# A change to a kernel

A Trainium2 kernel in Tile for eight cores. Each change is traced through the code before it is run; then its result is given, and at the end why.

## The inputs

From the reference program:

~~~python
D_MODEL = 1024
BATCH = 1
SEQ = 1024
DEPTH = 1
CHUNK = 64
N_META = 16
Q_BLOCK = 128
EPS = 1e-6
NEG_INF = -1e30
ROPE_BASE = 10000.0
FOX_HEADS = 8
FOX_HEAD_DIM = D_MODEL // (2 * FOX_HEADS)
FOX_WIDTH = FOX_HEADS * FOX_HEAD_DIM
MLA_HEADS = 8
MLA_NOPE_DIM = 64
MLA_ROPE_DIM = 32
MLA_V_DIM = D_MODEL // (2 * MLA_HEADS)
MLA_Q_RANK = D_MODEL // 4
MLA_KV_RANK = D_MODEL // 8
MLA_QK_DIM = MLA_NOPE_DIM + MLA_ROPE_DIM
MLA_WIDTH = MLA_HEADS * MLA_V_DIM
D_MIX = FOX_WIDTH + MLA_WIDTH
IN_SPLITS = (FOX_WIDTH, FOX_WIDTH, FOX_WIDTH, FOX_HEADS, FOX_WIDTH,
             MLA_Q_RANK, MLA_KV_RANK, MLA_ROPE_DIM, MLA_WIDTH)
D_IN = sum(IN_SPLITS)
kernel_name = "hybrid_fox_mla_parallel_heads"
_drawn_inputs = setup_float32
def setup_float32(seed: int = 0) -> dict:
    key = jax.random.key(0)
    ks = jax.random.split(key, 14)
    n = jax.random.normal
    f32 = jnp.float32
    return {
        "x": n(ks[0], (BATCH, SEQ, D_MODEL), f32),
        "meta": n(ks[1], (N_META, D_MODEL), f32),
        "norm_pre": 1.0 + 0.05 * n(ks[2], (DEPTH, D_MODEL), f32),
        "norm_post": 1.0 + 0.05 * n(ks[3], (DEPTH, D_MODEL), f32),
        "w_in": n(ks[4], (DEPTH, D_MODEL, D_IN), f32) * D_MODEL ** -0.5,
        "b_f": 2.0 + 0.5 * n(ks[5], (DEPTH, FOX_HEADS), f32),
        "q_norm": 1.0 + 0.05 * n(ks[6], (DEPTH, MLA_Q_RANK), f32),
        "w_uq": n(ks[7], (DEPTH, MLA_Q_RANK, MLA_HEADS * MLA_QK_DIM), f32) * MLA_Q_RANK ** -0.5,
        "kv_norm": 1.0 + 0.05 * n(ks[8], (DEPTH, MLA_KV_RANK), f32),
        "w_ukv": n(ks[9], (DEPTH, MLA_KV_RANK, MLA_HEADS * (MLA_NOPE_DIM + MLA_V_DIM)), f32) * MLA_KV_RANK ** -0.5,
        "w_out": n(ks[10], (DEPTH, D_MIX, D_MODEL), f32) * D_MIX ** -0.5,
    }
def setup_float32(seed=0):
    import zlib
    import numpy as np
    out = dict(_drawn_inputs(seed))
    spreads = {}
    factors = {'q_norm': 5.054, 'kv_norm': 3.14}
    for name, (base, spread) in spreads.items():
        noise = np.random.default_rng([zlib.crc32(name.encode()), seed]).standard_normal(out[name].shape)
        drawn = base * np.exp(spread * noise) if base else spread * noise
        out[name] = __import__('jax').numpy.asarray(drawn.astype(out[name].dtype))
    for name, factor in factors.items():
        out[name] = (out[name] * factor).astype(out[name].dtype)
    return out
def setup_inputs():
    return {k: jnp.asarray(v).astype(jnp.bfloat16) for k, v in setup_float32(0).items()}
~~~

## The kernel

This version passes the check below.

~~~python
import numpy as np
import ml_dtypes
from concourse import mybir
import concourse.bass as bass
from concourse.masks import make_identity
from concourse.libnrt import PhysicalAddress
from concourse import replica_groups as rgs
BF = mybir.dt.bfloat16
F32 = mybir.dt.float32
A = mybir.AluOpType
AF = mybir.ActivationFunctionType
X = mybir.AxisListType.X
PSUM = bass.MemoryType.PSUM
NEG = -1e30
EPS = 1e-6
def input_shard_spec():
    return {}
def _consts():
    p = np.arange(128)
    bf = ml_dtypes.bfloat16
    triS = np.where(p[None, :] > p[:, None], NEG, 0.0)
    triT = triS.T
    mlaS = np.where((p[None, :] >= 64) & (p[:, None] < 64), NEG, 0.0)
    mlaT = mlaS.T
    upper = (p[:, None] <= p[None, :])
    group = ((p[:, None] % 32) == (p[None, :] % 32))
    metacol = (p < 16)[:, None]
    cb = np.concatenate([triS, triT, mlaS, mlaT, upper, group, metacol], axis=1).astype(bf)
    pos = np.concatenate([np.arange(1024) + 16, np.minimum(p, 15)]).astype(np.float32)
    inv = np.float32(10000.0) ** (-np.arange(0, 32, 2, dtype=np.float32) / np.float32(32))
    ang = pos[:, None] * inv[None, :].astype(np.float32)
    rope = np.concatenate([np.cos(ang), np.sin(ang)], axis=1).astype(np.float32)
    return cb, rope
def kernel(tc, ins, outs):
    nc = tc.nc
    cb_np, rope_np = _consts()
    ALL = [list(range(8))]
    x = ins["x"][0]
    w_in = ins["w_in"][0].rearrange("(k p) c -> p k c", p=128)
    nc.scalar.preload_act_table_set("natural_log_exp_and_others")
    with tc.tile_pool(name="sb", bufs=1) as pool, \
            tc.tile_pool(name="rot", bufs=3) as rot, \
            tc.tile_pool(name="pp", bufs=1, space=PSUM) as pp, \
            tc.manual_schedule():
        def bank(tag, bufs, dt=F32, n=512):
            return pp.tile([128, n], dt, name=tag, tag=tag, bufs=bufs)
        def col(ap, n):
            return ap.rearrange("p (k o) -> p k o", o=1).broadcast_to([128, ap.shape[1], n])
        junkw = pool.tile([128, 512], BF, name="junkw")
        nc.vector.memset(junkw[:].bitcast(F32), 0.0)
        xT = pool.tile([128, 8, 1024], BF, name="xT")
        xTm = pool.tile([128, 8, 128], BF, name="xTm")
        g8 = pool.tile([8, 128], BF, name="g8")
        nc.sync.dma_start(out=g8[:], in_=ins["norm_pre"][0].rearrange("(k p) -> k p", p=128))
        def load_x(t0, t1):
            nc.sync.dma_start_transpose(out=xT[:, :, 128 * t0:128 * t1], in_=x[128 * t0:128 * t1, :])
        load_x(0, 1)
        ident_t = pool.tile([128, 128], BF, name="ident")
        make_identity(nc, ident_t[:])
        ident = ident_t[:]
        apid = nc.scalar.partition_id()
        dpid = nc.vector.partition_id()
        gpid = nc.gpsimd.partition_id()
        wqk_raw = pool.tile([128, 8, 128], BF, name="wqk_raw")
        wn_raw = pool.tile([128, 8, 193], BF, name="wn_raw")
        def load_w(eng, i, dst, off, n=64):
            eng.dma_start(out=dst, in_=w_in[:, :, bass.ds(i * n + off, n)])
        load_w(nc.scalar, apid, wqk_raw[:, :, 0:64], 0)
        load_w(nc.scalar, apid, wqk_raw[:, :, 64:128], 512)
        load_w(nc.scalar, apid, wn_raw[:, :, 0:64], 1024)
        load_x(1, 2)
        pid = nc.sync.partition_id()
        load_w(nc.gpsimd, gpid, wn_raw[:, :, 64:65], 1536, 1)
        load_x(2, 3)
        load_x(3, 4)
        nc.vector.memset(xTm[:].bitcast(F32), 0.0)
        nc.sync.dma_start_transpose(out=xTm[:, :, 0:16], in_=ins["meta"][:, :])
        load_x(4, 6)
        load_x(6, 8)
        wlat = pool.tile([128, 8, 416], BF, name="wlat")
        nc.sync.dma_start(out=wlat[:], in_=w_in[:, :, 2056:2472])
        cb_d = nc.inline_tensor(cb_np)
        cb = pool.tile([128, 769], BF, name="cb")
        nc.sync.dma_start(out=cb[:], in_=cb_d[:, :])
        triS, triT, mlaS, mlaT = (cb[:, 128 * n:128 * n + 128] for n in range(4))
        bfb = pool.tile([128, 1], BF, name="bfb")
        nc.sync.dma_start(out=bfb[:], in_=ins["b_f"][0:1, bass.ds(pid, 1)].partition_broadcast(128))
        norms = pool.tile([128, 3], BF, name="norms")
        nc.sync.dma_start(out=norms[:, 0:2], in_=ins["q_norm"][0].rearrange("(k p) -> p k", p=128))
        nc.sync.dma_start(out=norms[:, 2:3], in_=ins["kv_norm"][0].rearrange("(k p) -> p k", p=128))
        rope_d = nc.inline_tensor(rope_np)
        rope_own = pool.tile([128, 32], F32, name="rope_own")
        nc.sync.dma_start(out=rope_own[:], in_=rope_d[bass.ds(pid * 128, 128), :])
        rope_meta = pool.tile([128, 32], F32, name="rope_meta")
        nc.sync.dma_start(out=rope_meta[:], in_=rope_d[1024:1152, :])
        wuq = pool.tile([128, 2, 768], BF, name="wuq")
        nc.sync.dma_start(out=wuq[:], in_=ins["w_uq"][0].rearrange("(k p) c -> p k c", p=128))
        wukv = pool.tile([128, 1024], BF, name="wukv")
        nc.sync.dma_start(out=wukv[:], in_=ins["w_ukv"][0])
        load_w(nc.sync, pid, wn_raw[:, :, 65:129], 1544)
        load_w(nc.sync, pid, wn_raw[:, :, 129:193], 2472)
        wukv_own = pool.tile([128, 128], BF, name="wukv_own")
        nc.sync.dma_start(out=wukv_own[:], in_=ins["w_ukv"][0][:, bass.ds(pid * 128, 128)])
        wout = pool.tile([128, 8, 1024], BF, name="wout")
        gpost = pool.tile([128, 256], BF, name="gpost")
        xres = pool.tile([128, 4, 256], BF, name="xres")
        def late_loads():
            for n in range(2):
                nc.sync.dma_start(out=wout[64 * n:64 * n + 64, :, :],
                                  in_=ins["w_out"][0][512 * n:512 * n + 512, :].rearrange("(r p) c -> p r c", p=64))
            xv = x.rearrange("(q t) d -> t q d", q=4)
            for g in range(4):
                nc.sync.dma_start(out=gpost[32 * g:32 * g + 32, :],
                                  in_=ins["norm_post"][0, 256 * g:256 * g + 256].partition_broadcast(32))
                nc.sync.dma_start(out=xres[32 * g:32 * g + 32, :, :],
                                  in_=xv[bass.ds(pid * 32, 32), :, 256 * g:256 * g + 256])
        eps = pool.tile([128, 1], F32, name="eps")
        nc.vector.memset(eps[:], EPS)
        onec = pool.tile([128, 1], BF, name="onec")
        nc.vector.memset(onec[:], 1.0)
        one32 = pool.tile([128, 1], F32, name="one32")
        nc.vector.memset(one32[:], 1.0)
        ones9 = pool.tile([128, 9], F32, name="ones9")
        nc.vector.memset(ones9[:], 1.0)
        gps0 = pp.tile([128, 8], BF, name="gps0", tag="C", bufs=1)
        nc.tensor.transpose(gps0[:], g8[:], ident_t[0:8, 0:8])
        gpre = pool.tile([128, 8], BF, name="gpre")
        nc.vector.tensor_copy(gpre[:], gps0[:])
        metaG = pool.tile([128, 8, 128], BF, name="metaG")
        pay = pool.tile([128, 8, 322], BF, name="pay")
        qT = pool.tile([128, 1024], BF, name="qT")
        kT = pool.tile([128, 1152], BF, name="kT")
        nc.gpsimd.memset(qT[64:128, :].bitcast(F32), 0.0)
        nc.gpsimd.memset(kT[64:128, :].bitcast(F32), 0.0)
        nc.gpsimd.memset(qT[64:67, :], 1.0)
        nc.gpsimd.memset(kT[96:97, 0:1040], 1.0)
        V = pool.tile([128, 9, 65], BF, name="V")
        nc.gpsimd.memset(V[:, 0:8, 64:65], 1.0)
        ones32 = pool.tile([128, 128], F32, name="ones32")
        nc.gpsimd.memset(ones32[:], 1.0)
        ones32 = ones32[:]
        mcol = {}
        for h in ("fox", "mla"):
            mcol[h] = pool.tile([128, 8, 3], F32, name=f"mcol_{h}")
            nc.gpsimd.memset(mcol[h][:], -3e38)
        kn = pool.tile([128, 8, 97], BF, name="kn")
        nc.gpsimd.memset(kn[:, :, 96:97], 1.0)
        nc.gpsimd.tensor_tensor(metaG[:], xTm[:], col(gpre[:], 128), A.mult)
        nc.gpsimd.memset(pay[:].bitcast(F32), 0.0)
        nc.gpsimd.memset(pay[:, :, 320:321], 1.0)
        ygs_t = [pool.tile([128, 8, 256], BF, name=f"yg{p}") for p in range(4)]
        for yg in ygs_t:
            nc.gpsimd.memset(yg[:].bitcast(F32), 0.0)
        upper_t = pool.tile([128, 257], F32, name="upper_t")
        upper, group, mcolmask = upper_t[:, 0:128], upper_t[:, 128:256], upper_t[:, 256:257]
        knm = pool.tile([128, 97], BF, name="knm")
        Vm = pool.tile([128, 65], BF, name="Vm")
        kTm = pool.tile([128, 128], BF, name="kTm")
        nc.gpsimd.memset(kTm[:].bitcast(F32), 0.0)
        norm32 = pool.tile([128, 3], F32, name="norm32")
        bf32 = pool.tile([128, 1], F32, name="bf32")
        negm = pool.tile([128, 9], F32, name="negm")
        nc.gpsimd.memset(negm[:, 1:9], -1.0)
        def late_setup():
            nc.gpsimd.tensor_copy(upper_t[:], cb[:, 512:769])
            for dst in (V[:, 8, 64:65], knm[:, 96:97], Vm[:, 64:65]):
                nc.gpsimd.tensor_copy(dst, mcolmask)
            nc.gpsimd.tensor_copy(norm32[:], norms[:])
            nc.gpsimd.tensor_copy(bf32[:], bfb[:])
            nc.gpsimd.tensor_scalar(negm[:, 0:1], mcolmask, -1.0, None, A.mult)
        wn = pool.tile([128, 8, 193], BF, name="wn")
        wqk = pool.tile([128, 8, 128], BF, name="wqk")
        nc.vector.scalar_tensor_tensor(wqk[:, :, 0:64], wqk_raw[:, :, 0:64], 0.125, col(gpre[:], 64), A.mult, A.mult)
        nc.vector.tensor_tensor(wqk[:, :, 64:128], wqk_raw[:, :, 64:128], col(gpre[:], 64), A.mult)
        def fold_wn(c0, c1):
            nc.vector.tensor_tensor(wn[:, :, c0:c1], wn_raw[:, :, c0:c1], col(gpre[:], c1 - c0), A.mult)
        def warm(n, w=512):
            ps = bank("B", 2)
            for _ in range(n):
                nc.tensor.matmul(ps[:, 0:w], lhsT=junkw[:, 0:128], rhs=junkw[:, 0:w], start=True, stop=True)
        r = pool.tile([128, 9], F32, name="r")
        rh = pool.tile([128, 9], BF, name="rh")
        rl = pool.tile([128, 9], BF, name="rl")
        z = pool.tile([128, 9], F32, name="z")
        rbs = pool.tile([128, 1152], F32, name="rbs")
        ssall = bank("O", 2)
        def blk(t):
            return xTm[:] if t == 8 else xT[:, :, 128 * t:128 * t + 128]
        def rstd(dst, src, n):
            nc.scalar.activation(dst, src, AF.Ln, bias=eps[:], scale=1.0 / n)
            nc.scalar.activation(dst, dst, AF.Exp, scale=-0.5)
        sqs, qkb, natb = {}, {}, {}
        def square(t, dve=False):
            sqs[t] = rot.tile([128, 8, 128], BF, name="sq", tag="sq", bufs=6)
            if dve:
                nc.vector.tensor_tensor(sqs[t][:], blk(t), blk(t), A.mult)
            else:
                nc.scalar.activation(sqs[t][:], blk(t), AF.Square)
        def qk_mm(t):
            if t % 2 == 0:
                qkb[t] = bank("A", 3)
            ps, src = qkb[t - t % 2], blk(t)
            for k in range(8):
                nc.tensor.matmul(ps[:, 128 * (t % 2):128 * (t % 2) + 128], lhsT=wqk[:, k, :], rhs=src[:, k, :],
                                 start=(k == 0), stop=(k == 7))
        def ss_mm(t):
            for k in range(8):
                nc.tensor.matmul(ssall[:, t:t + 1], lhsT=sqs[t][:, k, :], rhs=onec[:], start=(k == 0), stop=(k == 7))
        def r_of(t0, n):
            rr = r[:, t0:t0 + n]
            rstd(rr, ssall[:, t0:t0 + n], 1024)
            nc.vector.tensor_copy(rh[:, t0:t0 + n], rr)
            nc.vector.tensor_tensor(rl[:, t0:t0 + n], rr, rh[:, t0:t0 + n], A.subtract)
        nv = {}
        def natv(t):
            half, u = (1, t - 4) if t >= 4 else (0, t)
            if half not in nv:
                nv[half] = bank("B", 2)
            src = blk(t)
            for k in range(8):
                nc.tensor.matmul(nv[half][:, 65 * u:65 * u + 65], lhsT=src[:, k, :], rhs=wn[:, k, 0:65],
                                 start=(k == 0), stop=(k == 7))
        gb = {}
        def natg(t):
            if t % 4 == 0:
                gb[t // 4] = bank("A", 3)
            src, o = blk(t), 128 * (t % 4)
            for k in range(8):
                nc.tensor.matmul(gb[t // 4][:, o:o + 128], lhsT=src[:, k, :], rhs=wn[:, k, 65:193],
                                 start=(k == 0), stop=(k == 7))
        def evac_g(h):
            nc.vector.tensor_tensor(gates[h][:], gb[h][:].rearrange("p (b c) -> p b c", b=4),
                                    col(r[:, 4 * h:4 * h + 4], 128), A.mult)
        def rb_mm(t0, n):
            rb = bank("C", 1)
            for u in range(n):
                j = t0 + u
                o = rb[:, 128 * u:128 * u + 128]
                nc.tensor.matmul(o, lhsT=rh[:, j:j + 1].to_broadcast([128, 128]), rhs=ident, start=True, stop=False)
                nc.tensor.matmul(o, lhsT=rl[:, j:j + 1].to_broadcast([128, 128]), rhs=ident, start=False, stop=True)
            nc.scalar.copy(rbs[:, 128 * t0:128 * (t0 + n)], rb[:, 0:128 * n])
        def evac_z(half):
            t0, n = (4, 5) if half else (0, 4)
            src = nv[half][:, 0:65 * n].rearrange("p (b c) -> p b c", b=n)
            nc.vector.tensor_tensor(z[:, 1 + t0:5 + t0], src[:, 0:4, 64], r[:, t0:t0 + 4], A.mult)
            if half:
                nc.vector.tensor_tensor(z[:, 0:1], src[:, 4, 64:65], r[:, 8:9], A.mult)
        def evac_v(half):
            t0, n = (4, 5) if half else (0, 4)
            src = nv[half][:, 0:65 * n].rearrange("p (b c) -> p b c", b=n)
            nc.vector.tensor_tensor(V[:, t0:t0 + n, 0:64], src[:, :, 0:64], col(r[:, t0:t0 + n], 64), A.mult)
        def evac_qk(t0, n):
            c0, w = 128 * t0, 128 * n
            if t0 < 8:
                nc.vector.tensor_tensor(qT[0:64, c0:c0 + w], qkb[t0][0:64, 0:w], rbs[0:64, c0:c0 + w], A.mult)
            nc.vector.tensor_tensor(kT[0:64, c0:c0 + w], qkb[t0][64:128, 0:w], rbs[64:128, c0:c0 + w], A.mult)
        gates = [pool.tile([128, 4, 128], F32, name=f"gates{h}") for h in range(2)]
        gE = [pool.tile([128, 4, 128], F32, name=f"gE{h}") for h in range(2)]
        gs = [pool.tile([128, 4, 128], BF, name=f"gs{h}") for h in range(2)]
        def silu_a(h):
            nc.gpsimd.tensor_scalar(gE[h][:], gates[h][:], -1.0, 80.0, A.mult, A.min)
        def silu_b(h):
            nc.scalar.activation(gE[h][:], gE[h][:], AF.Exp)
            nc.gpsimd.tensor_scalar(gE[h][:], gE[h][:], 1.0, None, A.add)
        def silu_c(h):
            nc.vector.reciprocal(gE[h][:], gE[h][:])
            nc.gpsimd.tensor_tensor(gs[h][:], gates[h][:], gE[h][:], A.mult)
        nz = pool.tile([128, 9], F32, name="nz")
        lf = pool.tile([128, 9], F32, name="lf")
        pre = pool.tile([128, 9], F32, name="pre")
        ncum = pool.tile([128, 9], F32, name="ncum")
        n3 = pool.tile([128, 9, 3], BF, name="n3")
        def logf():
            nc.vector.tensor_scalar(z[:], z[:], bf32[:, 0:1], None, A.add)
            nc.vector.scalar_tensor_tensor(nz[:], z[:], -1.0, z[:], A.mult, A.min)
            nc.scalar.activation(nz[:], nz[:], AF.Exp)
            nc.scalar.activation(nz[:], nz[:], AF.Ln, bias=one32[:])
            nc.vector.scalar_tensor_tensor(lf[:], z[:], 0.0, nz[:], A.min, A.subtract)
            nc.vector.tensor_tensor(lf[:, 0:1], lf[:, 0:1], mcolmask, A.mult)
            nc.vector.memset(pre[:, 0:1], 0.0)
            nc.vector.tensor_tensor_scan(pre[:, 1:9], ones9[:, 0:8], lf[:, 0:8], 0.0, A.mult, A.add)
        def cum_mm():
          cps = bank("C", 1)
          nc.tensor.matmul(cps[:, 0:9], lhsT=upper, rhs=lf[:], start=True, stop=False)
          nc.tensor.matmul(cps[:, 0:9], lhsT=ones32, rhs=pre[:], start=False, stop=True)
          return cps
        def cum_parts(cps):
          nc.vector.tensor_tensor(n3[:, :, 0], cps[:, 0:9], negm[:], A.mult)
          nc.vector.tensor_tensor(ncum[:], cps[:, 0:9], negm[:], A.mult)
          nc.vector.tensor_tensor(n3[:, :, 1], ncum[:], n3[:, :, 0], A.subtract)
          nc.vector.tensor_tensor(ncum[:], ncum[:], n3[:, :, 0], A.subtract)
          nc.vector.tensor_tensor(n3[:, :, 2], ncum[:], n3[:, :, 1], A.subtract)
        def cum_rows(c):
            tiles = range(4 * c, min(9, 4 * c + 4))
            cr = bank("B", 2) if c < 2 else bank("C", 1)
            for u, j in enumerate(tiles):
                src = 0 if j == 8 else j + 1
                nc.tensor.matmul(cr[0:3, 128 * u:128 * u + 128], lhsT=n3[:, src, :], rhs=ident, start=True, stop=True)
            nn = 128 * len(tiles)
            if c == 1:
                nc.vector.tensor_copy(kT[64:67, 512 * c:512 * c + nn], cr[0:3, 0:nn])
            else:
                nc.scalar.copy(kT[64:67, 512 * c:512 * c + nn], cr[0:3, 0:nn])
        ownG = pool.tile([128, 8, 128], BF, name="ownG")
        rown = pool.tile([128, 1], F32, name="rown")
        qn = pool.tile([128, 8, 96], BF, name="qn")
        rp = pool.tile([128, 8, 64], F32, name="rp")
        e = pool.tile([128, 8, 322], BF, name="e")
        ems_t = [pool.tile([128, 8, 32], BF, name=f"em{p}") for p in range(4)]
        chan = {}
        yos = []
        def send(dst, src, **kw):
            cc, sems = chan["cc"], chan["sems"]
            sem = sems.pop(0)
            inc = cc.remote_dma_broadcast_einops(dst, src, remote_sem=sem, **kw)
            cc.wait_inc(sem, inc, acquire=[dst])
        def rope(dst, src, tab, nh, scl, eng=None):
            eng = eng or nc.vector
            c = tab[:, 0:16].rearrange("p (o f) -> p o f", o=1).broadcast_to([128, nh, 16])
            s = tab[:, 16:32].rearrange("p (o f) -> p o f", o=1).broadcast_to([128, nh, 16])
            tmp = rot.tile([128, nh, 64], F32, name="rp", tag=f"rp{nh}", bufs=2)
            for o, (xs, t) in enumerate((((0, 16), c), ((16, 32), s), ((0, 16), s), ((16, 32), c))):
                if scl is None:
                    eng.tensor_tensor(tmp[:, :, 16 * o:16 * o + 16], src[:, :, xs[0]:xs[1]], t, A.mult)
                else:
                    eng.scalar_tensor_tensor(tmp[:, :, 16 * o:16 * o + 16], src[:, :, xs[0]:xs[1]], scl, t, A.mult, A.mult)
            eng.tensor_tensor(dst[:, :, 0:16], tmp[:, :, 0:16], tmp[:, :, 16:32], A.subtract)
            eng.tensor_tensor(dst[:, :, 16:32], tmp[:, :, 32:48], tmp[:, :, 48:64], A.add)
        latb = {}
        ro, rm = rown[:], r[:, 8:9]
        cl = pool.tile([128, 416], BF, name="cl")
        clm = pool.tile([128, 160], BF, name="clm")
        junk = pool.tile([128, 256], F32, name="junk")
        s2 = pool.tile([128, 3], F32, name="s2")
        rs2 = pool.tile([128, 3], F32, name="rs2")
        cT = pool.tile([128, 512], BF, name="cT")
        kr1 = pool.tile([128, 1, 32], BF, name="kr1")
        qr = pool.tile([128, 8, 32], F32, name="qr")
        def lat_mm():
            nc.vector.tensor_copy(rown[:], r[:, bass.ds(dpid, 1)])
            lat = bank("A", 3)
            for k in range(8):
                nc.tensor.matmul(lat[:, 0:416], lhsT=ownG[:, k, :], rhs=wlat[:, k, :], start=(k == 0), stop=(k == 7))
            return lat
        def lat_evac(lat):
            nc.vector.tensor_scalar(cl[:], lat[:, 0:416], ro, None, A.mult)
            nc.scalar.activation(junk[:], cl[:, 0:256], AF.Square, accum_out=s2[:, 0:1])
            nc.scalar.activation(junk[:, 0:128], cl[:, 256:384], AF.Square, accum_out=s2[:, 1:2])
            rstd(rs2[:, 0:1], s2[:, 0:1], 256)
            rstd(rs2[:, 1:2], s2[:, 1:2], 128)
            rope(kr1[:], cl[:, 384:416].rearrange("p (o f) -> p o f", o=1), rope_own[:], 1, None, nc.gpsimd)
            nc.gpsimd.tensor_copy(kn[:, :, 64:96], kr1[:].broadcast_to([128, 8, 32]))
        def lat_tp():
            tp = bank("O", 2, BF, 1024)
            for n in range(3):
                nc.tensor.transpose(tp[:, 128 * n:128 * n + 128], cl[:, 128 * n:128 * n + 128], ident)
            for n in range(3):
                nc.vector.tensor_scalar(cT[:, 128 * n:128 * n + 128], tp[:, 128 * n:128 * n + 128], norm32[:, n:n + 1], None, A.mult)
        def latm_mm():
            latm = bank("A", 3)
            for k in range(8):
                nc.tensor.matmul(latm[:, 0:160], lhsT=metaG[:, k, :], rhs=wlat[:, k, 256:416], start=(k == 0), stop=(k == 7))
            nc.vector.tensor_scalar(clm[:], latm[:, 0:160], rm, None, A.mult)
            nc.scalar.activation(junk[:, 0:128], clm[:, 0:128], AF.Square, accum_out=s2[:, 2:3])
            rstd(rs2[:, 2:3], s2[:, 2:3], 128)
            rope(knm[:, 64:96].rearrange("p (o f) -> p o f", o=1), clm[:, 128:160].rearrange("p (o f) -> p o f", o=1),
                 rope_meta[:], 1, None, nc.gpsimd)
        def latm_tp():
            tp = bank("A", 3, BF, 1024)
            nc.tensor.transpose(tp[:, 0:128], clm[:, 0:128], ident)
            nc.vector.tensor_scalar(cT[:, 384:512], tp[:, 0:128], norm32[:, 2:3], None, A.mult)
        def mla_q(n):
            qp = bank("A", 3)
            for k in range(2):
                nc.tensor.matmul(qp[:, 0:384], lhsT=cT[:, 128 * k:128 * k + 128], rhs=wuq[:, k, 384 * n:384 * n + 384],
                                 start=(k == 0), stop=(k == 1))
            v = qp[:, 0:384].rearrange("p (h c) -> p h c", h=4)
            nc.scalar.activation(qr[:, 4 * n:4 * n + 4, :], v[:, :, 64:96], AF.Copy, scale=rs2[:, 0:1])
            nc.scalar.activation(qn[:, 4 * n:4 * n + 4, 0:64], v[:, :, 0:64], AF.Copy, scale=rs2[:, 0:1])
            if n == 1:
                rope(qn[:, :, 64:96], qr[:], rope_own[:], 8, None)
        def mla_kv(n):
            kvp = bank("A", 3)
            nc.tensor.matmul(kvp[:], lhsT=cT[:, 256:384], rhs=wukv[:, 512 * n:512 * n + 512], start=True, stop=True)
            v = kvp[:].rearrange("p (h c) -> p h c", h=4)
            if n == 0:
                nc.scalar.activation(kn[:, 0:4, 0:64], v[:, :, 0:64], AF.Copy, scale=rs2[:, 1:2])
                nc.scalar.activation(pay[:, 0:4, 256:320], v[:, :, 64:128], AF.Copy, scale=rs2[:, 1:2])
            else:
                nc.vector.tensor_scalar(kn[:, 4:8, 0:64], v[:, :, 0:64], rs2[:, 1:2], None, A.mult)
                nc.vector.tensor_scalar(pay[:, 4:8, 256:320], v[:, :, 64:128], rs2[:, 1:2], None, A.mult)
        def mla_kvm():
            kvm = bank("A", 3)
            nc.tensor.matmul(kvm[:, 0:128], lhsT=cT[:, 384:512], rhs=wukv_own[:], start=True, stop=True)
            nc.scalar.activation(knm[:, 0:64], kvm[:, 0:64], AF.Copy, scale=rs2[:, 2:3])
            nc.scalar.activation(Vm[:, 0:64], kvm[:, 64:128], AF.Copy, scale=rs2[:, 2:3])
        def mla_tk():
            tk = bank("B", 2, BF, 1024)
            for hh in range(8):
                nc.tensor.transpose(tk[0:97, 128 * hh:128 * hh + 128], kn[:, hh, :], ident)
            nc.scalar.copy(pay[0:97, :, 128:256], tk[0:97, :].rearrange("p (h c) -> p h c", h=8))
        def mla_tm():
            tm = bank("A", 3, BF, 1024)
            nc.tensor.transpose(tm[0:97, 0:128], knm[:], ident)
            nc.scalar.copy(kTm[0:97, :], tm[0:97, 0:128])
        def mla_tq():
            tq = bank("B", 2, BF, 1024)
            for hh in range(8):
                nc.tensor.transpose(tq[0:96, 128 * hh:128 * hh + 128], qn[:, hh, :], ident)
            nc.vector.tensor_copy(pay[0:96, :, 0:128], tq[0:96, :].rearrange("p (h c) -> p h c", h=8))
        def mla_send():
            send(e[:], pay[:], rearrange="R P S F -> S P R F")
        def q_of(h, i, rows):
            return qT[0:rows, 128 * i:128 * i + 128] if h == "fox" else e[0:rows, i, 0:128]
        def k_of(h, j, rows):
            if h == "fox":
                return kT[0:rows, 128 * j:128 * j + 128]
            return kTm[0:rows, :] if j == 8 else e[0:rows, j, 128:256]
        def v_of(h, j):
            if h == "fox":
                return V[:, j, :]
            return Vm[:] if j == 8 else e[:, j, 256:321]
        def kspan(h, j0, j1, rows):
            if h == "fox":
                return kT[0:rows, 128 * j0:128 * j1].rearrange("p (j c) -> p j c", c=128)
            return e[0:rows, j0:j1, 128:256]
        def max_meta(h):
            ps = bank("B", 2)
            for i in range(8):
                nc.tensor.matmul(ps[:, 16 * i:16 * i + 16], lhsT=q_of(h, i, 128), rhs=k_of(h, 8, 128)[:, 0:16],
                                 start=True, stop=True)
            nc.vector.tensor_reduce(mcol[h][:, :, 2], ps[:, 0:128].rearrange("p (i c) -> p i c", i=8), axis=X, op=A.max)
        def max_block(h, i):
            for c in range(i // 4 + 1):
                j0, j1 = 4 * c, min(i + 1, 4 * c + 4)
                n = 128 * (j1 - j0)
                ps = bank("B", 2)
                last = j1 == i + 1
                nc.tensor.matmul(ps[:, 0:n], lhsT=q_of(h, i, 128), rhs=kspan(h, j0, j1, 128), start=True, stop=not last)
                if last:
                    nc.tensor.matmul(ps[:, n - 128:n], lhsT=ident, rhs=triS if h == "fox" else mlaS, start=False, stop=True)
                nc.vector.tensor_reduce(mcol[h][:, i, c:c + 1], ps[:, 0:n], axis=X, op=A.max)
            if i % 2:
                mb = rot.tile([128, 2], BF, name="mb", tag="mb")
                nc.vector.tensor_reduce(mb[:], mcol[h][:, i - 1:i + 1, :], axis=X, op=A.max, negate=True)
                mbs[h, i // 2] = mb
        mbs = {}
        def max_rows(h, p):
            mb = mbs[h, p]
            ps = bank("C", 1)
            for u in range(2):
                nc.tensor.matmul(ps[:, 128 * u:128 * u + 128], lhsT=mb[:, u:u + 1].to_broadcast([128, 128]), rhs=ident,
                                 start=True, stop=True)
            if h == "fox":
                nc.scalar.copy(qT[96:97, 256 * p:256 * p + 256], ps[96:97, 0:256])
            else:
                nc.scalar.copy(e[96:97, 2 * p:2 * p + 2, 0:128], ps[96:97, 0:256].rearrange("p (j c) -> p j c", c=128))
        mix = pool.tile([128, 8, 128], BF, name="mix")
        mixu = pool.tile([128, 8, 64], F32, name="mixu")
        Obank = {}
        def gate_fox(h):
            nc.gpsimd.tensor_tensor(mix[:, 4 * h:4 * h + 4, 0:64], mixu[:, 4 * h:4 * h + 4, :], gs[h][:, :, 0:64], A.mult)
        finished = set()
        pend = []
        def finish_block(h, i):
            O = Obank.pop((h, i))
            finished.add((h, i))
            rc = rot.tile([128, 1], F32, name="rc", tag="rc")
            nc.vector.reciprocal(rc[:], O[:, 64:65])
            if h == "fox":
                nc.vector.tensor_scalar(mixu[:, i, :], O[:, 0:64], rc[:, 0:1], None, A.mult)
                return
            o0 = 64
            nc.vector.scalar_tensor_tensor(mix[:, i, o0:o0 + 64], O[:, 0:64], rc[:, 0:1], gs[i // 4][:, i % 4, o0:o0 + 64], A.mult, A.mult)
        def flush():
            P, grp = pend.pop(0)
            for u, (h, i, j) in enumerate(grp):
                if j == 8:
                    Obank[h, i] = bank("O", 2)[:, 0:65]
                nc.tensor.matmul(Obank[h, i], lhsT=P[:, 128 * u:128 * u + 128], rhs=v_of(h, j),
                                 start=(j == 8), stop=(j == i))
                if j == i:
                    finish_block(h, i)
        def soft_group(grp):
            ps = bank("A", 3)
            for u, (h, i, j) in enumerate(grp):
                o = ps[:, 128 * u:128 * u + 128]
                diag = j == i
                nc.tensor.matmul(o, lhsT=k_of(h, j, 128), rhs=q_of(h, i, 128), start=True, stop=not diag)
                if diag:
                    nc.tensor.matmul(o, lhsT=ident, rhs=triT if h == "fox" else mlaT, start=False, stop=True)
            P = rot.tile([128, 512], BF, name="P", tag="P", bufs=4)
            n = 128 * len(grp)
            nc.scalar.activation(P[:, 0:n], ps[:, 0:n], AF.Exp, scale=1.0 if grp[0][0] == "fox" else 96.0 ** -0.5)
            pend.append((P, grp))
            if len(pend) > 2:
                flush()
        def groups(h, i0, i1):
            tiles = [(h, i, j) for i in range(i0, i1) for j in [8] + list(range(i + 1))]
            return [tiles[n:n + 4] for n in range(0, len(tiles), 4)]
        yw = outs[0][0]
        def piece(p):
            tp2 = bank("B", 2, BF, 1024)
            for u in range(2):
                nc.tensor.transpose(tp2[:, 128 * u:128 * u + 128], mix[:, 2 * p + u, :], ident)
            mt = rot.tile([128, 8, 32], BF, name="mt", tag="mt", bufs=4)
            nc.vector.tensor_copy(mt[:].rearrange("p s f -> p (s f)"), tp2[:, 0:256])
            em = ems_t[p]
            send(em[:], mt[:], rearrange="R P S F -> S P R F")
            return em
        ypb = {}
        def to_root(p, yg, yo):
            cc, sem = chan["cc"], chan["sems"].pop(0)
            yos.append(yo)
            for arm in tc.SwitchCoreId([mybir.EngineType.Pool], n=256):
                rank = arm.logical % 8
                node = arm.node_id_4
                phys = [rgs.logical_to_physical_core_id(arm.logical - rank + k, node) for k in range(8)]
                root = PhysicalAddress.from_phys(phys[0], node_id=node)
                masks = [rgs.get_dma_mask_from_physical(one, phys[0]) for one in phys]
                incs = [bin(m).count("1") for m in masks]
                cc.remote_dma(yg[:, rank, :], yo[:], remote_sem=sem, local_sem=chan["sent"], pid=root.pnc,
                              routing_id=root.rid, dma_engine_mask=masks[rank])
                if rank == 0:
                    cc.wait_inc(sem, sum(incs), acquire=[yg[:]])
                if len(yos) == 4:
                    cc.wait_inc(chan["sent"], 4 * incs[rank], acquire_for_writing=[one[:] for one in yos],
                                block_collective=True)
        def outproj_a(p):
            em = ems[p]
            yp = bank("A", 3)
            for rr_ in range(8):
                for g in range(4):
                    nc.tensor.matmul(yp[32 * g:32 * g + 32, 0:256], lhsT=em[:, rr_, :], rhs=wout[:, rr_, 256 * g:256 * g + 256],
                                     start=(rr_ == 0), stop=(rr_ == 7), tile_position=(0, 32 * g))
            js = rot.tile([128, 256], F32, name="js", tag="js", bufs=2)
            s1 = rot.tile([128, 1], F32, name="s1", tag="s1", bufs=2)
            nc.scalar.activation(js[:], yp[:, 0:256], AF.Square, scale=1.0 / 32, accum_out=s1[:])
            ypb[p] = yp, s1
        def outproj_b(p):
            yp, s1 = ypb.pop(p)
            gps = bank("C", 1)
            nc.tensor.matmul(gps[:, 0:1], lhsT=group, rhs=s1[:], start=True, stop=True)
            t1 = rot.tile([128, 256], F32, name="t1", tag="t1", bufs=2)
            nc.vector.tensor_tensor(t1[:], yp[:, 0:256], gpost[:], A.mult)
            r1 = rot.tile([128, 1], F32, name="r1", tag="r1", bufs=2)
            rstd(r1[:], gps[:, 0:1], 1)
            yo = rot.tile([128, 256], BF, name="yo", tag="yo", bufs=4)
            nc.vector.scalar_tensor_tensor(yo[:], t1[:], r1[:, 0:1], xres[:, p, :], A.mult, A.add)
            yg = ygs_t[p]
            to_root(p, yg, yo)
            for g in range(4):
                dst = yw[256 * p:256 * p + 256, 256 * g:256 * g + 256].rearrange("(r t) f -> t r f", r=8)
                nc.sync.dma_start(out=dst, in_=yg[32 * g:32 * g + 32, :, :])
        warm(8)
        square(0)
        qk_mm(0)
        warm(1)
        square(1)
        qk_mm(1)
        fold_wn(0, 65)
        ss_mm(0)
        ss_mm(1)
        natv(0)
        natv(1)
        square(2)
        r_of(0, 2)
        qk_mm(2)
        natv(2)
        square(3)
        qk_mm(3)
        natv(3)
        rb_mm(0, 2)
        square(8, True)
        evac_qk(0, 2)
        ss_mm(2)
        ss_mm(3)
        ss_mm(8)
        r_of(2, 2)
        r_of(8, 1)
        qk_mm(8)
        natv(8)
        square(4)
        square(5, True)
        rb_mm(2, 2)
        evac_qk(2, 2)
        rb_mm(8, 1)
        evac_qk(8, 1)
        evac_z(0)
        evac_v(0)
        qk_mm(4)
        natv(4)
        qk_mm(5)
        natv(5)
        ss_mm(4)
        ss_mm(5)
        square(6)
        square(7, True)
        r_of(4, 2)
        rb_mm(4, 2)
        evac_qk(4, 2)
        qk_mm(6)
        natv(6)
        qk_mm(7)
        natv(7)
        nc.vector.tensor_tensor(ownG[:], xT[:, :, bass.ds(dpid * 128, 128)], col(gpre[:], 128), A.mult)
        ss_mm(6)
        ss_mm(7)
        r_of(6, 2)
        late_setup()
        evac_z(1)
        logf()
        lat = lat_mm()
        cps = cum_mm()
        lat_evac(lat)
        lat_tp()
        cum_parts(cps)
        rb_mm(6, 2)
        evac_qk(6, 2)
        evac_v(1)
        mla_q(0)
        mla_q(1)
        mla_kv(0)
        mla_kv(1)
        outs_all = [e[:]] + [t[:] for t in ems_t] + [t[:] for t in ygs_t]
        with tc.collective(replica_groups=ALL, shared_outs=outs_all, sems=10) as cc:
            chan["cc"], chan["sems"], chan["sent"] = cc, list(cc.sems[:9]), cc.sems[9]
            cum_rows(2)
            cum_rows(0)
            max_meta("fox")
            mla_tk()
            mla_tq()
            mla_send()
            late_loads()
            max_block("fox", 0)
            max_block("fox", 1)
            fold_wn(65, 193)
            cum_rows(1)
            max_rows("fox", 0)
            max_block("fox", 2)
            for t in range(4):
                natg(t)
            evac_g(0)
            silu_a(0)
            max_block("fox", 3)
            silu_b(0)
            def gates_two():
                for t in range(4, 8):
                    natg(t)
                evac_g(1)
                silu_a(1)
            extra = [latm_mm, lambda: silu_c(0), gates_two, latm_tp, mla_kvm, lambda: silu_b(1), mla_tm, lambda: silu_c(1)]
            ems = {}
            outd, opened = [], {}
            clock = [0]
            when = {}
            def advance():
                clock[0] += 1
                for q in range(4):
                    if ("mla", 2 * q + 1) in finished and q not in fin:
                        fin[q] = clock[0]
                q = len(ems)
                if q in fin and clock[0] > fin[q]:
                    ems[q] = piece(q)
                    when[q] = clock[0]
                for q in range(4):
                    if q in ems and q not in opened and clock[0] - when[q] >= 4:
                        outproj_a(q)
                        opened[q] = clock[0]
                    elif q in opened and q not in outd and clock[0] - opened[q] >= 2:
                        outproj_b(q)
                        outd.append(q)
            fin = {}
            todo, gated = [], 0
            for step in range(8):
                h, p = ("fox", "mla")[step // 4], step % 4
                todo += [(h, i, j) for i in (2 * p, 2 * p + 1) for j in [8] + list(range(i + 1))]
                grps = []
                while len(todo) >= 4:
                    grps.append(todo[:4])
                    todo = todo[4:]
                blocks = []
                if step + 2 < 8:
                    h2, p2 = ("fox", "mla")[(step + 2) // 4], (step + 2) % 4
                    blocks = [(h2, 2 * p2), (h2, 2 * p2 + 1)]
                if step == 2:
                    max_meta("mla")
                rows = [("R", (("fox", "mla")[(step + 1) // 4], (step + 1) % 4))] if step + 1 < 8 else []
                seq = [("G", g) for g in grps[:1]] + [("M", m) for m in blocks[:1]] + [("G", g) for g in grps[1:2]] + rows
                seq += [("G", g) for g in grps[2:3]] + [("M", m) for m in blocks[1:]] + [("G", g) for g in grps[3:]]
                for kind, arg in seq:
                    if kind == "G":
                        soft_group(arg)
                    elif kind == "M":
                        max_block(*arg)
                    else:
                        max_rows(*arg)
                    if extra:
                        extra.pop(0)()
                    if ("fox", 3) in finished and gated == 0 or ("fox", 7) in finished and gated == 1:
                        gate_fox(gated)
                        gated += 1
                    advance()
            while pend:
                flush()
            while len(ems) < 4:
                ems[len(ems)] = piece(len(ems))
            for q in range(4):
                if q not in opened:
                    outproj_a(q)
                if q not in outd:
                    outproj_b(q)
~~~

## The check

Each version is built for the chip and then run in the instruction-level simulator with its race detector on. The run must end, and the outputs must be finite and agree with the reference within bounds. A version can fail by a data race, a semaphore race, a deadlock, NaN or inf, wrong values, a read of memory that it has not written, or a refusal by the build. The simulator fills memory that was never written with NaN and refuses most reads of bytes that still belong to an earlier tile. Tile gives a tile its slot at its first write; tiles of one tag take their slots in the order in which the code first writes them, while other ready work may be reordered; a deadlock over slots is found when the kernel is built. The race detector takes semaphore waits and drains, with what follows from them, as order. Queue order serves between TensorE's matmuls and transposes, except in the row-tile case below; on another engine it does not order a compute instruction's write after an earlier compute instruction's read, whatever the distance. It also counts as data races, when nothing orders them, two engines on one PSUM bank and 32-partition quadrant, reads included; two matmuls from different row tiles of one tiling mode into one bank and quadrant; and two Pool instructions in which different Q7 cores both read or both write the same 16 partitions, the cores being counted from each operand's start partition. A wait on an engine's compute instruction covers its earlier compute instructions. Most reads of SBUF or PSUM bytes last written under another tensor's name are refused, padding included.

## Change 1, to the kernel above

~~~diff
--- before.py
+++ after.py
@@ -93,12 +93,12 @@
         nc.sync.dma_start(out=rope_own[:], in_=rope_d[bass.ds(pid * 128, 128), :])
         rope_meta = pool.tile([128, 32], F32, name="rope_meta")
         nc.sync.dma_start(out=rope_meta[:], in_=rope_d[1024:1152, :])
+        load_w(nc.sync, pid, wn_raw[:, :, 65:129], 1544)
+        load_w(nc.sync, pid, wn_raw[:, :, 129:193], 2472)
         wuq = pool.tile([128, 2, 768], BF, name="wuq")
         nc.sync.dma_start(out=wuq[:], in_=ins["w_uq"][0].rearrange("(k p) c -> p k c", p=128))
         wukv = pool.tile([128, 1024], BF, name="wukv")
         nc.sync.dma_start(out=wukv[:], in_=ins["w_ukv"][0])
-        load_w(nc.sync, pid, wn_raw[:, :, 65:129], 1544)
-        load_w(nc.sync, pid, wn_raw[:, :, 129:193], 2472)
         wukv_own = pool.tile([128, 128], BF, name="wukv_own")
         nc.sync.dma_start(out=wukv_own[:], in_=ins["w_ukv"][0][:, bass.ds(pid * 128, 128)])
         wout = pool.tile([128, 8, 1024], BF, name="wout")
@@ -172,8 +172,8 @@
         wqk = pool.tile([128, 8, 128], BF, name="wqk")
         nc.vector.scalar_tensor_tensor(wqk[:, :, 0:64], wqk_raw[:, :, 0:64], 0.125, col(gpre[:], 64), A.mult, A.mult)
         nc.vector.tensor_tensor(wqk[:, :, 64:128], wqk_raw[:, :, 64:128], col(gpre[:], 64), A.mult)
-        def fold_wn(c0, c1):
-            nc.vector.tensor_tensor(wn[:, :, c0:c1], wn_raw[:, :, c0:c1], col(gpre[:], c1 - c0), A.mult)
+        def fold_wn(c0, c1, eng=None):
+            (eng or nc.vector).tensor_tensor(wn[:, :, c0:c1], wn_raw[:, :, c0:c1], col(gpre[:], c1 - c0), A.mult)
         def warm(n, w=512):
             ps = bank("B", 2)
             for _ in range(n):
@@ -223,7 +223,7 @@
         gb = {}
         def natg(t):
             if t % 4 == 0:
-                gb[t // 4] = bank("A", 3)
+                gb[t // 4] = bank("O", 2)
             src, o = blk(t), 128 * (t % 4)
             for k in range(8):
                 nc.tensor.matmul(gb[t // 4][:, o:o + 128], lhsT=src[:, k, :], rhs=wn[:, k, 65:193],
@@ -261,9 +261,8 @@
             nc.gpsimd.tensor_scalar(gE[h][:], gates[h][:], -1.0, 80.0, A.mult, A.min)
         def silu_b(h):
             nc.scalar.activation(gE[h][:], gE[h][:], AF.Exp)
-            nc.gpsimd.tensor_scalar(gE[h][:], gE[h][:], 1.0, None, A.add)
-        def silu_c(h):
-            nc.vector.reciprocal(gE[h][:], gE[h][:])
+            nc.scalar.activation(gE[h][:], gE[h][:], AF.Ln, bias=one32[:])
+            nc.scalar.activation(gE[h][:], gE[h][:], AF.Exp, scale=-1.0)
             nc.gpsimd.tensor_tensor(gs[h][:], gates[h][:], gE[h][:], A.mult)
         nz = pool.tile([128, 9], F32, name="nz")
         lf = pool.tile([128, 9], F32, name="lf")
@@ -280,7 +279,7 @@
             nc.vector.memset(pre[:, 0:1], 0.0)
             nc.vector.tensor_tensor_scan(pre[:, 1:9], ones9[:, 0:8], lf[:, 0:8], 0.0, A.mult, A.add)
         def cum_mm():
-          cps = bank("C", 1)
+          cps = bank("O", 2)
           nc.tensor.matmul(cps[:, 0:9], lhsT=upper, rhs=lf[:], start=True, stop=False)
           nc.tensor.matmul(cps[:, 0:9], lhsT=ones32, rhs=pre[:], start=False, stop=True)
           return cps
@@ -344,10 +343,9 @@
             return lat
         def lat_evac(lat):
             nc.vector.tensor_scalar(cl[:], lat[:, 0:416], ro, None, A.mult)
-            nc.scalar.activation(junk[:], cl[:, 0:256], AF.Square, accum_out=s2[:, 0:1])
-            nc.scalar.activation(junk[:, 0:128], cl[:, 256:384], AF.Square, accum_out=s2[:, 1:2])
-            rstd(rs2[:, 0:1], s2[:, 0:1], 256)
-            rstd(rs2[:, 1:2], s2[:, 1:2], 128)
+            nc.scalar.activation(junk[:], cl[:, 0:256], AF.Square, scale=256.0 ** -0.5, accum_out=s2[:, 0:1])
+            nc.scalar.activation(junk[:, 0:128], cl[:, 256:384], AF.Square, scale=128.0 ** -0.5, accum_out=s2[:, 1:2])
+            rstd(rs2[:, 0:2], s2[:, 0:2], 1)
             rope(kr1[:], cl[:, 384:416].rearrange("p (o f) -> p o f", o=1), rope_own[:], 1, None, nc.gpsimd)
             nc.gpsimd.tensor_copy(kn[:, :, 64:96], kr1[:].broadcast_to([128, 8, 32]))
         def lat_tp():
@@ -395,7 +393,7 @@
             nc.scalar.activation(knm[:, 0:64], kvm[:, 0:64], AF.Copy, scale=rs2[:, 2:3])
             nc.scalar.activation(Vm[:, 0:64], kvm[:, 64:128], AF.Copy, scale=rs2[:, 2:3])
         def mla_tk():
-            tk = bank("B", 2, BF, 1024)
+            tk = bank("A", 3, BF, 1024)
             for hh in range(8):
                 nc.tensor.transpose(tk[0:97, 128 * hh:128 * hh + 128], kn[:, hh, :], ident)
             nc.scalar.copy(pay[0:97, :, 128:256], tk[0:97, :].rearrange("p (h c) -> p h c", h=8))
@@ -404,7 +402,7 @@
             nc.tensor.transpose(tm[0:97, 0:128], knm[:], ident)
             nc.scalar.copy(kTm[0:97, :], tm[0:97, 0:128])
         def mla_tq():
-            tq = bank("B", 2, BF, 1024)
+            tq = bank("A", 3, BF, 1024)
             for hh in range(8):
                 nc.tensor.transpose(tq[0:96, 128 * hh:128 * hh + 128], qn[:, hh, :], ident)
             nc.vector.tensor_copy(pay[0:96, :, 0:128], tq[0:96, :].rearrange("p (h c) -> p h c", h=8))
@@ -603,53 +601,56 @@
         natv(6)
         qk_mm(7)
         natv(7)
-        nc.vector.tensor_tensor(ownG[:], xT[:, :, bass.ds(dpid * 128, 128)], col(gpre[:], 128), A.mult)
+        nc.gpsimd.tensor_tensor(ownG[:], xT[:, :, bass.ds(gpid * 128, 128)], col(gpre[:], 128), A.mult)
         ss_mm(6)
         ss_mm(7)
         r_of(6, 2)
         late_setup()
         evac_z(1)
         logf()
+        fold_wn(65, 193, nc.gpsimd)
         lat = lat_mm()
         cps = cum_mm()
+        rb_mm(6, 2)
         lat_evac(lat)
         lat_tp()
+        evac_qk(6, 2)
         cum_parts(cps)
-        rb_mm(6, 2)
-        evac_qk(6, 2)
-        evac_v(1)
+        natg(0)
+        natg(1)
         mla_q(0)
         mla_q(1)
+        natg(2)
+        natg(3)
         mla_kv(0)
         mla_kv(1)
+        evac_g(0)
+        silu_a(0)
         outs_all = [e[:]] + [t[:] for t in ems_t] + [t[:] for t in ygs_t]
         with tc.collective(replica_groups=ALL, shared_outs=outs_all, sems=10) as cc:
             chan["cc"], chan["sems"], chan["sent"] = cc, list(cc.sems[:9]), cc.sems[9]
-            cum_rows(2)
-            cum_rows(0)
-            max_meta("fox")
+            natg(4)
+            natg(5)
             mla_tk()
+            natg(6)
             mla_tq()
             mla_send()
             late_loads()
+            natg(7)
+            cum_rows(2)
+            cum_rows(0)
+            evac_v(1)
+            max_meta("fox")
             max_block("fox", 0)
             max_block("fox", 1)
-            fold_wn(65, 193)
-            cum_rows(1)
+            evac_g(1)
+            silu_b(0)
+            silu_a(1)
             max_rows("fox", 0)
             max_block("fox", 2)
-            for t in range(4):
-                natg(t)
-            evac_g(0)
-            silu_a(0)
+            cum_rows(1)
             max_block("fox", 3)
-            silu_b(0)
-            def gates_two():
-                for t in range(4, 8):
-                    natg(t)
-                evac_g(1)
-                silu_a(1)
-            extra = [latm_mm, lambda: silu_c(0), gates_two, latm_tp, mla_kvm, lambda: silu_b(1), mla_tm, lambda: silu_c(1)]
+            extra = [latm_mm, latm_tp, mla_kvm, lambda: silu_b(1), mla_tm]
             ems = {}
             outd, opened = [], {}
             clock = [0]
~~~

### Trace

1. The diff, in order.
 - Sync queue: the two `load_w` into `wn_raw[:, :, 65:193]` move ahead of `wuq` and `wukv`.
 - `fold_wn` gains an engine argument.
 - `natg`: `gb` moves from tag A (3) to tag O (2).
 - `silu_b`: add and reciprocal become ACT `Ln(1+x)` and `Exp(-x)`; `silu_c` disappears, its Pool multiply moves into `silu_b`.
 - `cum_mm`: `cps` moves from C to O.
 - `lat_evac`: 1/n goes into the `Square` scale, with one `rstd` over `s2[:, 0:2]`.
 - `mla_tk`, `mla_tq`: B to A.
 - Main order: `ownG` and `fold_wn(65, 193)` on Pool; `rb_mm(6, 2)`, `evac_qk(6, 2)`, `natg`, `evac_g`, `silu_*` earlier; `cum_rows`, `evac_v(1)`, `max_meta` later; `extra` shrinks from 8 to 5.

2. Loads. The two moved DMAs use the same `pid` on the same engine and write disjoint columns. `wn_raw[:, :, 64:65]` is a separate DMA from gpsimd. `wuq` and `wukv` still precede `mla_q` and `mla_kv`. Each consumer depends on its own load, so queue position carries no data order.

3. Tag O, two slots. First writes in code order: `ssall` (O0), `cps` (O1), `tp` of `lat_tp` (O0), `gb[0]`, `gb[1]`, then `Obank` tiles.
 - `tp` needs `ssall` free: its last reader is `rstd` in `r_of(6, 2)`, earlier in code.
 - `gb[0]` at `natg(0)` needs `tp` or `cps` free: the `tensor_scalar` to `cT` and `cum_parts(cps)` come before.
 - `gb[1]` at `natg(4)` finds the other free: the three `tensor_scalar` to `cT` and `cum_parts(cps)` both precede it.
 - The first `Obank` needs `gb[0]` free: `evac_g(0)` stands before the collective. The second needs `gb[1]`: `evac_g(1)` stands before the step loop, and `flush` begins only at the third `soft_group`.
 No release lies behind its own waiter.

4. Tag A, three slots: `qkb[0]` A0, `qkb[2]` A1, `qkb[8]` A2, `qkb[4]` A0, `qkb[6]` A1, `lat` A2, `mla_q(0)` A0, then `mla_q(1)`. Could `mla_q(1)` wait on `qkb[6]` for ever? `evac_qk(6, 2)` now stands before `cum_parts`, hence before `mla_q(1)`. Then the two `kvp` tiles, `tk` and `tq`, each evacuated at once. A bf16 [128, 1024] tile is 2 KiB, one bank. Total banks 3+2+2+1 = 8.

5. Tag B, two slots: warm B0, warm B1, `nv[0]` B0, `nv[1]` B1. `evac_v(1)` moved after `cum_rows(0)`, which takes a B tile while `nv[1]` is held. Does that stall? `cum_rows(0)` is the fifth tile and takes B0, whose `nv[0]` was drained by `evac_z(0)` and `evac_v(0)`. `max_meta("fox")` takes B1 after `evac_v(1)`. `mla_tk` and `mla_tq` are now on A. Tag C: `rb_mm(6, 2)` then `cum_rows(2)`, the former drained by its ACT copy. These allocations proceed.

6. Cross-engine order. Pool: `ownG`, `late_setup`, `fold_wn`, the rope of `kr1`. PE: `lat_mm` (waits `ownG`), `cum_mm` (waits DVE `logf`, which waits `late_setup`), `rb_mm`, `lat_tp` (waits DVE `cl`, which waits `lat`). ACT: the `rbs` copy before the `Square`s. DVE: `rown`, `cl`, the `cT` scalings, `evac_qk`, `cum_parts`. Pool's rope waits on `cl`, but nothing before `cl` waits on that rope. `fold_wn` waits only on DMAs and `gpre`. No cycle appears.

7. Pool legality and races. `ownG` uses `gpid`, the register Pool itself read, on a free-dimension slice; `xT`, `gpre`, `ownG` are all SBUF. The broadcast form is that of `metaG`. `fold_wn` also takes SBUF only. Every operand of the new lines starts at partition 0, so core k serves partitions 16k to 16k+15 in each, and among these lines no different core meets the same 16 partitions. The Trainium skill's GPSIMD page warns that consecutive Pool instructions do not join the cores; here no new Pool instruction reads partitions another core wrote. `wn` columns 0:65 (DVE) and 65:193 (Pool) are disjoint, and `natg` reads the latter after the Pool write through Tile's dependency.

8. Gates. `gE = min(-g, 80)`, then `Exp`, `Ln` with bias 1, `Exp` with scale -1: exp(-ln(1+e^-g)) = 1/(1+e^-g). For large g it is 1. The order is `silu_a(0)` before `silu_b(0)`, and `silu_a(1)` before the fourth item of `extra`. With step 0 holding 5 tiles, one group is formed and `seq` is G, M, R, M: four pops, so `silu_b(1)` runs in step 0 and `mla_tm` on the first pop of step 1. `gs[0]` is written before `gate_fox(0)`, and `gs[1]` long before `gate_fox(1)`. `kTm` is complete before `max_meta("mla")` at step 2. The dropped `silu_c` left no other reader.

9. `lat_evac`. `Square(x/16)` summed over 256 gives the mean, and likewise 128**-0.5. `rstd(..., 1)` takes `Ln(s2 + eps)`: the same quantity, eps outside the mean as before. Columns 0 and 1 are both written first by the two `accum_out`; column 2 still belongs to `latm_mm`.

10. `cum_rows(1)` now follows `max_block("fox", 2)`. Which `kT` columns are read before it? Blocks 0, 1 and 2 read at most columns 0:384, covered by `cum_rows(0)`; `max_meta` reads 1024:1040, covered by `cum_rows(2)`. Block 3 stops at 512. Block 4, in step 0, first needs 512:640 and comes later. `max_rows("fox", 0)` writes row 96 of columns 0:256 only after `max_meta` and blocks 0 and 1 read it as zero; block 2 reads columns 256:384. `V` tiles 4 to 8 are filled by `evac_v(1)` before any `flush`, and `V[:, 8, 64:65]` by `late_setup`.

11. PSUM neighbours. `gb` groups share a bank with `start` on each, but each eight-matmul group closes before the next, so cleared bits harm no open sum. `evac_g` depends on all four. `evac_z(1)` and `evac_v(1)` are both DVE on `nv[1]`, with no PE write to that bank between. `tk` is read by ACT only and `tq` by DVE only.

12. Collective. Pool work after `mla_send` (`silu_a(1)`, the `gs` multiplies) feeds nothing that any core's first send needs, so peers are not held. Semaphore uses are unchanged: nine popped, one for `sent`.

13. Weighing: the riskiest new access is `gb[0]` reusing a slot in O, closed by the `cT` scalings and `cum_parts(cps)` preceding `natg(0)`; next is `evac_v(1)` held past `cum_rows(0)`, closed by `nv[0]` being free. No fault was found, and the forecast is a pass.

Verdict before the run: it passes the check (chance of passing: 88 in 100).

### Result

The version passed the check.

## Why change 1 passed

A near version deadlocked:

~~~text
concourse.bass_interp.DeadlockException: Deadlock detected!
Tile C_591 (needed by I-592, InstMatmult from kernel.py::239) is waiting for a slot of tag 'C' (without tag= or offset=, a tile's tag is its name) of pool 'pp' (bufs=1); all of that tag's slots are held by C_588.
If the tiles on a line above must be live at the same time, raise bufs= for their tag or give some of them another tag.
Core 0, ins I-593, InstMatmult from kernel.py::240 deadlocked waiting for instruction I-592, InstMatmult from kernel.py::239 to start in instruction I-593
[cut]
~~~

From that version to this one:

~~~diff
--- before.py
+++ after.py
@@ -280,5 +280,5 @@
             nc.vector.tensor_tensor_scan(pre[:, 1:9], ones9[:, 0:8], lf[:, 0:8], 0.0, A.mult, A.add)
         def cum_mm():
-          cps = bank("C", 1)
+          cps = bank("O", 2)
           nc.tensor.matmul(cps[:, 0:9], lhsT=upper, rhs=lf[:], start=True, stop=False)
           nc.tensor.matmul(cps[:, 0:9], lhsT=ones32, rhs=pre[:], start=False, stop=True)
~~~

The most fragile place is the early `rb_mm(6, 2)`. The change moves it and `evac_qk(6, 2)` ahead of `cum_parts(cps)`, while `cps` stays live until `cum_parts` has read it. `rb_mm` takes `bank("C", 1)`, a tag with one slot. The line that keeps this right is `cps = bank("O", 2)`: C was last held by `rb_mm(4, 2)`, whose `nc.scalar.copy` drains it, so `rb_mm(6, 2)` can start.

The near version differs only in `cps = bank("C", 1)`. Its message has C_591, needed by matmul I-592, waiting for the slot held by C_588. The message names no variable, but by the hunk headers lines 239 and 240 are the two matmuls of `rb_mm`. The only `rb_mm` after `cum_mm` is `rb_mm(6, 2)`, and the one differing line puts `cps` in C just before it, so the waiting tile is its `rb` and the holder is `cps`. `cps` is released by `cum_parts` on VectorE, which the code places after `evac_qk(6, 2)`; that reads `rbs`, which needs the very `rb` matmuls that are waiting. The run ended in this deadlock, so `cum_parts` was not taken ahead of `evac_qk(6, 2)` and the cycle did not open. The rule is the message's: a tile waits while all slots of its tag are held.

In the kernel before the change `cps` was also in C, protected by `cum_parts(cps)` preceding `rb_mm(6, 2)`.

In O the new neighbours also fit: `tp` of `lat_tp` takes the slot of `ssall`, last read in `r_of(6, 2)`, and `gb[0]` finds a slot because the code reads out both `tp` and `cps` before `natg(0)`.

On a chip. No chip run of this version is shown, and a pass in the simulator leaves that open.

The trace in hindsight. The forecast was right. Step 3 carried it, by laying out tag O and finding each release before its waiter; step 6 listed `rb_mm` and `evac_qk` ahead of `cum_parts` and found no cycle. Neither said that this order would be fatal with `cps` in C, and step 13 ranked the reuse of a slot in O by `gb[0]` as riskiest, so the sharpest dependence went unnamed. Recounted: the 8 banks, the four pops in step 0 and the nine semaphores agree with the code. The result settles the slot doubts of steps 3 to 5 and, in the simulator, the race doubts of step 7. No step rested on left-out lines.

To carry over. When a change moves a tile's allocation ahead of the last reader of another tile, list the holders of its tag: with one slot, a reader queued behind work that needs the new tile, in an order that `tc.manual_schedule()` fixes as here, makes a cycle, and putting the longer-lived tile under another tag with a free slot removes it.
